# A change to a kernel

A Trainium2 kernel in Tile. Each change is traced through the code before it is run; then its result is given, and at the end why.

## The inputs

From the reference program:

~~~python
D_MODEL = 1024
BATCH = 1
SEQ = 1024
DEPTH = 1
RET_HEADS = 4
RET_DK = 128
RET_DV = 256
RET_CHUNK = 128
GLA_HEADS = 4
GLA_DK = 128
GLA_DV = 256
GLA_RANK = 16
GLA_TAU = 16.0
GLA_LOG_GATE_MIN = -1.0
GLA_CHUNK = 64
SWA_Q_HEADS = 16
SWA_KV_HEADS = 4
SWA_HEAD_DIM = 64
SWA_WINDOW = 128
N_BRANCH = 3
BRANCH_WIDTH = RET_HEADS * RET_DV
D_FF = -(-8 * D_MODEL // (3 * 256)) * 256
NORM_EPS = 1e-6
GN_EPS = 1e-5
IN_SPLITS = (
    RET_HEADS * RET_DK, RET_HEADS * RET_DK, RET_HEADS * RET_DV, RET_HEADS * RET_DV,
    GLA_HEADS * GLA_DK, GLA_HEADS * GLA_DK, GLA_HEADS * GLA_DV, GLA_HEADS * GLA_DV, GLA_RANK,
    SWA_Q_HEADS * SWA_HEAD_DIM, SWA_KV_HEADS * SWA_HEAD_DIM, SWA_KV_HEADS * SWA_HEAD_DIM,
    N_BRANCH * D_MODEL,
)
D_IN = sum(IN_SPLITS)
kernel_name = "hybrid_retnet_gla_swa_gated_block"
_drawn_inputs = setup_inputs
def setup_inputs(seed: int = 0) -> dict:
    key = jax.random.key(seed)
    ks = jax.random.split(key, 17)
    f32 = jnp.float32
    def nrm(k, shape, scale):
        return jax.random.normal(k, shape, f32) * scale
    def gain(k, n):
        return 1.0 + nrm(k, (DEPTH, n), 0.05)
    return {
        'x': nrm(ks[0], (BATCH, SEQ, D_MODEL), 1.0),
        'norm_mix_pre': gain(ks[1], D_MODEL),
        'norm_mix_post': gain(ks[2], D_MODEL),
        'w_in': nrm(ks[3], (DEPTH, D_MODEL, D_IN), D_MODEL ** -0.5),
        'ret_norm_w': gain(ks[4], RET_HEADS * RET_DV),
        'ret_norm_b': nrm(ks[5], (DEPTH, RET_HEADS * RET_DV), 0.02),
        'gla_w_alpha2': nrm(ks[6], (DEPTH, GLA_RANK, GLA_HEADS * GLA_DK), GLA_RANK ** -0.5),
        'gla_b_alpha': nrm(ks[7], (DEPTH, GLA_HEADS * GLA_DK), 0.1),
        'gla_norm_w': gain(ks[8], GLA_HEADS * GLA_DV),
        'attn_sinks': nrm(ks[9], (DEPTH, SWA_Q_HEADS), 0.5),
        'w_branch': nrm(ks[10], (DEPTH, N_BRANCH, BRANCH_WIDTH, D_MODEL), BRANCH_WIDTH ** -0.5),
        'w_out': nrm(ks[11], (DEPTH, D_MODEL, D_MODEL), D_MODEL ** -0.5),
        'norm_ffn_pre': gain(ks[12], D_MODEL),
        'norm_ffn_post': gain(ks[13], D_MODEL),
        'ffn_w_gate': nrm(ks[14], (DEPTH, D_MODEL, D_FF), D_MODEL ** -0.5),
        'ffn_w_up': nrm(ks[15], (DEPTH, D_MODEL, D_FF), D_MODEL ** -0.5),
        'ffn_w_down': nrm(ks[16], (DEPTH, D_FF, D_MODEL), D_FF ** -0.5),
    }
def setup_inputs(seed=0):
    import zlib
    import numpy as np
    out = dict(_drawn_inputs(seed))
    spreads = {}
    factors = {'ret_norm_b': 4.897, 'attn_sinks': 3.247}
    for name, (base, spread) in spreads.items():
        noise = np.random.default_rng([zlib.crc32(name.encode()), seed]).standard_normal(out[name].shape)
        drawn = base * np.exp(spread * noise) if base else spread * noise
        out[name] = __import__('jax').numpy.asarray(drawn.astype(out[name].dtype))
    for name, factor in factors.items():
        out[name] = (out[name] * factor).astype(out[name].dtype)
    return out
~~~

## The kernel

This version passes the check below. Parts that the changes do not touch are left out, as marked.

~~~python
from contextlib import ExitStack
import numpy as np
import concourse.bass as bass
import concourse.tile as tile
from concourse import mybir
from concourse._compat import with_exitstack
F32 = mybir.dt.float32
F32R = mybir.dt.float32r
AF = mybir.ActivationFunctionType
ALU = mybir.AluOpType
PSUM = bass.MemoryType.PSUM
DRAM = bass.MemoryType.DRAM
P = 128
S = 1024
D = 1024
NT = S // P
NK = D // P
H = 4
DK = 128
DV = 256
RANK = 16
W = 128
HQ = 16
HKV = 4
DH = 64
DFF = 2816
NF = DFF // P
MID = 64
EPS = 1e-6
GN_EPS = 1e-5
BIG = 1e30
TH = 512
NB = 18
ND = 45
RQ, RK, RV, RG = 0, 512, 1024, 2048
# ... lines 36 to 61 stand in the diff
    const = ctx.enter_context(tc.tile_pool(name="const", bufs=1))
    small = ctx.enter_context(tc.tile_pool(name="small", bufs=4))
    bp = ctx.enter_context(tc.tile_pool(name="bp", bufs=NB))
    dp = ctx.enter_context(tc.tile_pool(name="dp", bufs=ND))
    dram = ctx.enter_context(tc.tile_pool(name="dram", bufs=1, space=DRAM))
    psp = ctx.enter_context(tc.tile_pool(name="psp", bufs=8, space=PSUM))
    uid = [0]
    def nid():
        uid[0] += 1
        return uid[0]
    def bt(n, dt=F32):
        return bp.tile([P, TH], dt, name=f"{n}_{nid()}", tag="b")
    def br_(n):
        return bt(n, F32R)
    def dt_(n, dt=F32):
        return dp.tile([P, 1024], dt, name=f"{n}_{nid()}", tag="d")
    def bpair(n):
        t = dt_(n, F32R)
        return t[:, :TH], t[:, TH:]
    halves = lambda ap: [ap[:, ch * TH:(ch + 1) * TH] for ch in range(2)]
    def bank(n):
        return psp.tile([P, TH], F32, name=f"{n}_{nid()}", tag="ps")
    def raw_tile():
        return dt_("raw")
    def wt_pair():
        return dt_("wh", F32R), dt_("wl", F32R)
    def sm(n, cols):
        return small.tile([P, cols], F32, name=f"{n}_{nid()}", tag=n)
    def split(hi, lo, src, eng=None):
# ... lines 91 to 100 stand in the diff
        r = sm("rstd", 8)[:, :n]
        po.tensor_scalar(out=r, in0=ms, scalar1=eps, scalar2=None, op0=ALU.add)
        po.tensor_tensor(out=r, in0=r, in1=mhalf[:, :n], op=ALU.pow)
        return r
    def load_fm(wmat, c0):
        raw = raw_tile()
        sp.dma_start(out=raw.rearrange("p (k c) -> p k c", k=NK),
                     in_=wmat[:, c0:c0 + P].rearrange("(k p) c -> p k c", p=P))
        wh, wl = wt_pair()
        split(wh, wl, raw, lo_eng[0])
        return [(wh[:, k * P:(k + 1) * P], wl[:, k * P:(k + 1) * P]) for k in range(NK)]
    def load_tm(wmat, c0):
        res = []
        for half in range(2):
            raw = raw_tile()
            sp.dma_start(out=raw.rearrange("p (k c) -> p k c", k=4),
                         in_=wmat[half * 512:(half + 1) * 512, c0:c0 + 256].rearrange("(k p) c -> p k c", p=P))
            wh, wl = wt_pair()
# ... lines 119 to 121 left out
    def load_sv():
        res = []
        for k0, kn in ((0, 3), (3, 3), (6, 2)):
            raw = raw_tile()
# ... lines 126 to 129 left out
            wh, wl = wt_pair()
            split(wh[:, :kn * NSV], wl[:, :kn * NSV], raw[:, :kn * NSV], po)
            res += [(wh[:, k * NSV:(k + 1) * NSV], wl[:, k * NSV:(k + 1) * NSV]) for k in range(kn)]
        return res
    def load_row(wmat, r0):
        raw = raw_tile()
        sp.dma_start(out=raw, in_=wmat[r0:r0 + P, :])
        res = []
        for ch in range(2):
            a, b = bpair("row")
            split(a, b, raw[:, ch * TH:(ch + 1) * TH])
            res.append((a, b))
        return res
# ... lines 143 to 164 stand in the diff
        assert plan[i] == spec, (plan[i], spec)
        while len(ready) < len(plan) and sum(pairs[s[0]] for s in plan[i:len(ready) + 1]) <= 3:
            kind, m, c0 = plan[len(ready)]
            ready.append(load_sv() if kind == "sv" else (load_fm if kind == "fm" else load_tm)(mats[m], c0))
        at[0] += 1
        ws, ready[i] = ready[i], None
        return ws
    def proj_fm(ws, xs, ths=(0, 1)):
        ps = [bank("pf") for _ in ths]
        last = len(ws) - 1
        for k, ((wh, wl), x2) in enumerate(zip(ws, xs)):
            for p_, th in zip(ps, ths):
                pe.matmul(p_, lhsT=wh, rhs=x2[th][0], start=(k == 0), stop=False)
                pe.matmul(p_, lhsT=wh, rhs=x2[th][1], start=False, stop=False)
            for p_, th in zip(ps, ths):
                pe.matmul(p_, lhsT=wl, rhs=x2[th][0], start=False, stop=(k == last))
        return ps
    def proj_steps(spec, xs, done):
        ws = take(*spec)
        ps = [bank("pf"), bank("pf")]
        for k, ((wh, wl), x2) in enumerate(zip(ws, xs)):
# ... lines 186 to 194 left out
    def run(gen):
        for _ in gen:
            pass
    def mm3(ps, lhs, rhs, start, stop):
        (lh, ll), (rh, rl) = lhs, rhs
        pe.matmul(ps, lhsT=lh, rhs=rh, start=start, stop=False)
        pe.matmul(ps, lhsT=lh, rhs=rl, start=False, stop=False)
        pe.matmul(ps, lhsT=ll, rhs=rh, start=False, stop=stop)
    def proj_tm(ws, xs, th, j, ps):
        t = slice(j * P, (j + 1) * P)
        for k in range(NK):
            hi, lo = xs[k][th]
            mm3(ps, (hi[:, t], lo[:, t]), ws[k], k == 0, k == NK - 1)
    def rows_mm(lhs, rhs, apart=False):
        ps = [bank("pr"), bank("pr")]
# ... lines 210 to 222 left out
    sp.dma_start(out=ident, in_=cst_in[:, C_ID:C_ID + P])
    po.memset(mhalf, -0.5)
    xT = [[None, None] for _ in range(NK)]
# ... lines 226 to 263 left out
    def swa_values(*ts):
        pss = [bank("sv") for _ in ts]
        for k in range(NK):
            for t, ps in zip(ts, pss):
                hi, lo = (z[:, (t % 4) * P:(t % 4 + 1) * P] for z in xT[k][t // 4])
                mm3(ps[:, :NSV], (hi, lo), wsv[k], k == 0, k == NK - 1)
        for t, ps in zip(ts, pss):
            if t % 2 == 0:
                v2 = dt_("vhl", F32R)
                vhl.extend(v2[:, i * TH:(i + 1) * TH].rearrange("p (g c) -> p g c", g=HKV) for i in range(2))
            v = vhl[t]
            split(v[:, :, :DH], v[:, :, DH:], ps[:, :HKV * DH].rearrange("p (g c) -> p g c", g=HKV))
            ve.tensor_copy(out=ga[:, t, :], in_=ps[:, HKV * DH:NSV])
    xns = first_norm(0)
    first_transposes(0, xns)
    wsv = take("sv", "in", 0)
    xns = first_norm(1)
    swa_values(0, 1)
    swa_values(2)
# ... lines 283 to 295 stand in the diff
            for half in range(2):
                a = slice(half * DH, (half + 1) * DH)
                o = slice((1 - half) * DH, (2 - half) * DH)
                kh, kl = dt_("skh", F32R), dt_("skl", F32R)
                for th in range(2):
                    t = slice(th * TH, (th + 1) * TH)
                    split(kh[a, t], kl[a, t], ps[th][a, :])
                ve.tensor_copy(out=kh[o], in_=kh[a])
                ve.tensor_copy(out=kl[o], in_=kl[a])
                keys[kt * 2 + half] = (kh, kl)
        return proj_steps(("fm", "in", SK + kt * P), xT, done)
# ... lines 307 to 317 left out
        return proj_steps(("fm", "in", SQ + (2 * g + ct) * P), xT, done)
    def swa_scores(i):
# ... lines 320 to 327 left out
        bias = biases[g]
# ... lines 329 to 334 left out
        for pr in range(2):
# ... lines 336 to 352 left out
        ve.tensor_tensor(out=es, in0=nm, in1=snk[:, g * 4:g * 4 + 4], op=ALU.add)
        se.activation(out=es, in_=es, func=AF.Exp)
# ... lines 355 to 358 left out
        ve.tensor_tensor(out=es, in0=es, in1=rs, op=ALU.add)
        ve.reciprocal(out=rs, in_=es)
# ... lines 361 to 375 left out
    def swa_out(i, pts):
        g, n = divmod(i, NT)
        ps = bank("so")
# ... lines 379 to 384 left out
        p4 = ps.rearrange("p (i e t) -> p i e t", i=2, e=2)
        for e in range(2):
            dst = oo[0][e * DH:(e + 1) * DH, :, (n % 2) * P:(n % 2 + 1) * P]
# ... lines 388 to 397 left out
        sp.dma_start(out=al[:RANK, :], in_=alpha2)
        a3 = br_("a3")
        ve.tensor_copy(out=a3[:96, :], in_=zero[:96, :])
        se.copy(out=a3[:RANK, :], in_=al[:RANK, :])
        ve.tensor_tensor(out=a3[64:64 + RANK, :], in0=al[:RANK, :], in1=a3[:RANK, :], op=ALU.subtract)
        ve.tensor_copy(out=a3[32:32 + RANK, :], in_=a3[:RANK, :])
        gate_in["a"] = a3
        for th in range(2):
# ... lines 406 to 422 left out
        for th in range(2):
# ... lines 424 to 432 left out
        for th in range(2):
# ... lines 434 to 442 left out
        se.activation(out=end, in_=end, func=AF.Exp)
        se.activation(out=mid, in_=mid, func=AF.Exp)
# ... lines 445 to 447 left out
    def lin_qk(br, h, st):
        q0, k0 = (RQ, RK) if br == 0 else (GQ, GK)
        qf, kf = halves(dt_("qf")), halves(dt_("kf"))
        st["q"], st["k"] = qf, kf
        if br == 0:
            if h == 0:
                decay[0], decay[1] = halves(dt_("pp"))
                sp.dma_start(out=decay[0], in_=cst_in[:, C_PP:C_PP + H * P])
                sp.dma_start(out=decay[1], in_=cst_in[:, C_PM:C_PM + H * P])
            def scaled(dst, z):
                def done(ps):
                    mul = decay[z][:, h * P:(h + 1) * P].unsqueeze(1).broadcast_to([P, 4, P])
                    for th in range(2):
                        ve.tensor_tensor(out=chunked(dst[th]), in0=chunked(ps[th]), in1=mul, op=ALU.mult)
                return done
            done_q, done_k = scaled(qf, 0), scaled(kf, 1)
        else:
            for th in range(2):
                cent = gates_gla[h][0][th]
                se.activation(out=qf[th], in_=cent, func=AF.Exp)
                se.activation(out=kf[th], in_=cent, func=AF.Exp, scale=-1.0)
            def done_q(ps):
                for th in range(2):
                    ve.scalar_tensor_tensor(out=qf[th], in0=ps[th], scalar=DK ** -0.5, in1=qf[th],
                                            op0=ALU.mult, op1=ALU.mult)
            def done_k(ps):
                for th in range(2):
                    ve.tensor_tensor(out=kf[th], in0=ps[th], in1=kf[th], op=ALU.mult)
        yield from proj_steps(("fm", "in", q0 + h * DK), xT, done_q)
        yield from proj_steps(("fm", "in", k0 + h * DK), xT, done_k)
    def lin_scores(br, st):
        qs, ns, as_ = [], [], []
        for th in range(2):
# ... lines 481 to 493 left out
            a3, p3 = chunked(am), chunked(ps)
# ... lines 495 to 510 left out
    def lin_norm(br, y):
        mv = small.tile([P, 4, 2], F32, name=f"mv_{nid()}", tag="mv")
        yj = [y[:, j * DV:(j + 1) * DV] for j in range(4)]
        for j in range(4):
            st = sm("st", 6)
# ... lines 516 to 524 left out
        for j in range(4):
            if br == 0:
                ve.tensor_scalar(out=yj[j], in0=yj[j], scalar1=mv[:, j, 0:1], scalar2=r[:, j:j + 1],
                                 op0=ALU.subtract, op1=ALU.mult)
            else:
                ve.tensor_scalar(out=yj[j], in0=yj[j], scalar1=r[:, j:j + 1], scalar2=None, op0=ALU.mult)
    def lin_out(br, h, th, y, sgs):
        for i in range(2):
            ps = bank("yt")
            for j in range(4):
                pe.transpose(out=ps[:, j * P:(j + 1) * P], in_=y[:, j * DV + i * P:j * DV + (i + 1) * P],
# ... lines 536 to 541 stand in the diff
                ve.tensor_tensor(out=ot, in0=ot, in1=sgs[i, th], op=ALU.mult)
            else:
                ve.scalar_tensor_tensor(out=ot, in0=ps, scalar=vec[:, V_GW + c:V_GW + c + 1],
                                        in1=sgs[i, th], op0=ALU.mult, op1=ALU.mult)
            sp.dma_start(out=oT[br][c][:, th * TH:(th + 1) * TH], in_=ot)
# ... lines 547 to 553 stand in the diff
            vh, vl = dt_("vh", F32R), dt_("vl", F32R)
            for j in range(0, 4, 2):
                ps = bank("v")
                for j2 in range(2):
                    proj_tm(wv, xT, th, j + j2, ps[:, j2 * DV:(j2 + 1) * DV])
                    if j2 == 0:
                        yield
                e = slice(j * DV, (j + 2) * DV)
                split(vh[:, e], vl[:, e], ps)
                if th == 0 and j == 0:
                    st["s"] = lin_scores(br, st)
                st["v"] += [(vh[:, i * DV:(i + 1) * DV], vl[:, i * DV:(i + 1) * DV]) for i in (j, j + 1)]
                yield
    def lin_gates(br, h, st):
        g0 = RG if br == 0 else GG
        sgs = st["g"] = {}
        def silu_to(i):
            def done(ps):
                sgs[i, 0], sgs[i, 1] = halves(dt_("sg"))
                for th in range(2):
                    se.activation(out=sgs[i, th], in_=ps[th], func=AF.Silu)
            return done
        for i in range(2):
            yield from proj_steps(("fm", "in", g0 + h * DV + i * P), xT, silu_to(i))
    def lin_head(br, h, st, steps):
# ... lines 579 to 588 left out
        ys = [dt_("y"), dt_("y")]
        for c0 in range(0, NT, 2):
            pkv = bank("kv")
            po_ = bank("o")
            for c in (c0, c0 + 1):
# ... lines 594 to 599 left out
                if c < NT - 1:
# ... lines 601 to 610 left out
                    ve.scalar_tensor_tensor(out=uhl[1], in0=tmp, scalar=to_mid(c), in1=uhl[0], op0=ALU.mult,
                                            op1=ALU.subtract)
                    if c < NT - 2:
                        u = un
                        po.tensor_scalar(out=u, in0=tmp, scalar1=to_mid(c), scalar2=to_end(c + 1),
                                         op0=ALU.mult, op1=ALU.mult)
                if c == NT - 1:
                    se.copy(out=ys[1][:, 2 * DV:], in_=po_)
                next(steps)
            if c0 < NT - 2:
                se.copy(out=ys[c0 // 4][:, (c0 % 4) * DV:(c0 % 4 + 2) * DV], in_=po_)
# ... lines 622 to 628 stand in the diff
    run(swa_queries(0, 0))
    run(swa_queries(0, 1))
    state = {}
    def swa_fill():
        for g in range(1, HKV):
            if g == 2:
                yield from swa_keys(1)
            for ct in range(2):
                yield from swa_queries(g, ct)
        yield from lin_qk(0, 0, state)
# ... lines 639 to 648 left out
    for s in range(NT * HKV + 3):
        if s < NT * HKV:
            sc[s] = swa_scores(s)
        if 0 <= s - 1 < NT * HKV:
            swa_scale(s - 1, *sc[s - 1])
        if 0 <= s - 2 < NT * HKV:
            pts[s - 2] = swa_probs_t(s - 2, sc.pop(s - 2)[0])
        if s >= 3:
            swa_out(s - 3, pts.pop(s - 3))
        while filled < target[s]:
# ... lines 659 to 690 stand in the diff
        res = []
        for th in range(2):
            o = bpair("o")
            split(*o, raw[:, th * TH:(th + 1) * TH])
            res.append(o)
        return res
    mgd = [None] * NK
    ms_ = [[None, None] for _ in range(NK)]
    wo = []
# ... lines 700 to 706 stand in the diff
            dst = mgd[c][:, th * TH:(th + 1) * TH]
            if bi == 0:
# ... lines 709 to 732 stand in the diff
            if bi == nb - 1 and c == NK - 2:
# ... lines 734 to 743 stand in the diff
    wpost = dt_("wpost")
    sp.dma_start(out=wpost, in_=rows[0:1, :].partition_broadcast(P))
    def sum_sq(srcs, outs):
        ms = sm("ms2", 2)
        for ch in range(2):
            se.activation(out=outs[ch], in_=srcs[ch], func=AF.Square, scale=1.0 / 32.0, accum_out=ms[:, ch:ch + 1])
        r = sm("rr", 1)
        ve.scalar_tensor_tensor(out=r, in0=ms[:, 0:1], scalar=EPS, in1=ms[:, 1:2], op0=ALU.add, op1=ALU.add)
        po.tensor_tensor(out=r, in0=r, in1=mhalf[:, :1], op=ALU.pow)
        return r
# ... lines 754 to 766 left out
        sp.dma_start(out=xt, in_=x[t * P:(t + 1) * P, :])
# ... lines 768 to 773 left out
        sp.dma_start(out=x1d[t], in_=x1)
        xn = dt_("xn")
        ms = sm("ms", 1)
        se.activation(out=xn, in_=x1, func=AF.Square, scale=1.0 / 32.0, accum_out=ms)
        r = rstd_of(ms, 1, EPS)
        ve.tensor_scalar(out=xn, in0=x1, scalar1=r, scalar2=None, op0=ALU.mult)
        return xn
    def out_transpose(t, xn):
        th, ts_ = t // 4, slice((t % 4) * P, (t % 4 + 1) * P)
        if t % 4 == 0:
            for k in range(NK):
                h2f[k][th] = bt("h2f")
        for k0 in range(0, NK, 4):
            ps = bank("h2t")
            for k in range(k0, k0 + 4):
                pe.transpose(out=ps[:, (k - k0) * P:(k - k0 + 1) * P], in_=xn[:, k * P:(k + 1) * P], identity=ident)
# ... lines 790 to 896 stand in the diff
    for t in range(2):
        xns[t] = out_norm(t, pss[t], po)
    for c in range(NK):
        split_merged(c, 1)
    for t in range(2, NT):
        ps, = out_mm((t,))
        if t == 4:
            for t2 in range(3):
# ... lines 905 to 952 stand in the diff
    def down_load(tp, f):
        raw = raw_tile()
        sp.dma_start(out=raw, in_=w_down[f * P:(f + 1) * P, :])
        rf = bt("rf")
        sp.dma_start(out=rf, in_=fT[f][:, tp * TH:(tp + 1) * TH])
        wh, wl = wt_pair()
        split(wh, wl, raw)
        return moving("f", rf), list(zip(halves(wh), halves(wl)))
    def down_mm(ps, fs, ts_, first, last, chs=(0, 1)):
        for i, ((fh, fl), ws) in enumerate(fs):
# ... lines 963 to 969 left out
    blocks = [(tp, list(range(sum(sizes[:i]), sum(sizes[:i + 1])))) for tp in range(2) for i in range(len(sizes))]
    pss, nxt = {}, [down_load(*z) for z in [(blocks[0][0], f) for f in blocks[0][1]]]
    for bi, (tp, fs) in enumerate(blocks):
        cur = nxt
        if bi + 1 < len(blocks):
            nxt = [down_load(blocks[bi + 1][0], f) for f in blocks[bi + 1][1]]
        first, last = fs[0] == 0, fs[-1] == NF - 1
        for j in range(4):
            t = tp * 4 + j
            ts_ = slice(j * P, (j + 1) * P)
# ... lines 980 to 990 left out
            o = [bt("o"), bt("o")]
            r = sum_sq(pss[t], o)
            for ch in range(2):
                cs = slice(ch * TH, (ch + 1) * TH)
                ve.scalar_tensor_tensor(out=o[ch], in0=pss[t][ch], scalar=r, in1=wfp[ch], op0=ALU.mult, op1=ALU.mult)
                (po if t == NT - 1 and ch == 0 else ve).tensor_tensor(out=o[ch], in0=o[ch], in1=xt[:, cs], op=ALU.add)
                sp.dma_start(out=out[t * P:(t + 1) * P, cs], in_=o[ch])
            del pss[t]
def kernel(x, norm_mix_pre, norm_mix_post, w_in, ret_norm_w, ret_norm_b, gla_w_alpha2, gla_b_alpha, gla_norm_w,
           attn_sinks, w_branch, w_out, norm_ffn_pre, norm_ffn_post, ffn_w_gate, ffn_w_up, ffn_w_down):
# ... lines 1001 to 1012 stand in the diff
        "w_out": np.asarray(w_out)[0],
# ... lines 1014 to 1020 stand in the diff
    args = [nc.dram_tensor(k, v.shape, mybir.dt.from_np(v.dtype), kind="ExternalInput").ap()
            for k, v in arrays.items()]
    o = nc.dram_tensor("out_0", (S, D), F32, kind="ExternalOutput").ap()
    with tile.TileContext(nc) as tc:
        block_kernel(tc, *args, o)
    r = run_bass_kernel_spmd(nc, [arrays], core_ids=[0])
    return r.results[0]["out_0"].reshape(1, S, D)
~~~

## The check

Each version is built for the chip and then run in the instruction-level simulator with its race detector on. The run must end, and the outputs must be finite and agree with the reference within bounds. A version can fail by a data race, a semaphore race, a deadlock, NaN or inf, wrong values, a read of memory that it has not written, or a refusal by the build. The simulator fills memory that was never written with NaN and refuses most reads of bytes that still belong to an earlier tile. Tile gives a tile its slot at its first write; tiles of one tag take their slots in the order in which the code first writes them, while other ready work may be reordered; a deadlock over slots is found when the kernel is built.

## Change 1, to the kernel above

~~~diff
--- before.py
+++ after.py
@@ -36,26 +36,25 @@
 GQ, GK, GV, GG, GA = 3072, 3584, 4096, 5120, 6144
 SQ, SK, SV, GATE = 6160, 7184, 7440, 7696
 NSV = HKV * DH + RANK
-C_ID, C_CAUSAL, C_DIST, C_PP, C_PM, C_R = 0, 128, 256, 512, 1024, 1536
-NCONST = 1544
-V_PRE, V_RW, V_RB, V_GW, V_FFN, V_BA = 0, 8, 16, 24, 32, 40
-NVEC = 44
+C_ID, C_DIST, C_PP, C_PM = 0, 128, 384, 896
+NCONST = 1408
+V_PRE, V_RW, V_RB, V_GW, V_FFN, V_BA, V_SNK, V_R, V_CAUSAL = 0, 8, 16, 24, 32, 40, 44, 60, 68
+NVEC = 196
 def constants():
     c = np.zeros((P, NCONST), np.float32)
     i = np.arange(P, dtype=np.float64)
     c[:, C_ID:C_ID + P] = np.eye(P)
-    c[:, C_CAUSAL:C_CAUSAL + P] = i[:, None] <= i[None, :]
     dist = W + i[:, None] - np.arange(2 * W)[None, :]
     c[:, C_DIST:C_DIST + 2 * W] = np.where((dist >= 0) & (dist < W), dist, BIG)
     log_g = np.log1p(-np.exp2(-5.0 - np.arange(H, dtype=np.float32))).astype(np.float64)
     for h in range(H):
         c[:, C_PP + h * P:C_PP + (h + 1) * P] = (np.exp((i - MID) * log_g[h]) * DK ** -0.5)[None, :]
         c[:, C_PM + h * P:C_PM + (h + 1) * P] = np.exp((MID - i) * log_g[h])[None, :]
-        c[:, C_R + h] = np.exp(P * log_g[h])
-    c[:, C_R + H:C_R + 2 * H] = 1.0
-    return c
+    r = np.ones((P, 2 * H), np.float32)
+    r[:, :H] = np.exp(P * log_g)[None, :]
+    return c, r, (i[:, None] <= i[None, :]).astype(np.float32)
 @with_exitstack
-def block_kernel(ctx: ExitStack, tc: tile.TileContext, x, vecs, rows, sinks, alpha2, w_in, w_branch,
+def block_kernel(ctx: ExitStack, tc: tile.TileContext, x, vecs, rows, alpha2, w_in, w_branch,
                  w_out, w_gate, w_up, w_down, cst_in, out):
     nc = tc.nc
     pe, ve, se, po, sp = nc.tensor, nc.vector, nc.scalar, nc.gpsimd, nc.sync
@@ -91,10 +90,8 @@
         se.copy(out=hi, in_=src)
         (eng or ve).tensor_tensor(out=lo, in0=src, in1=hi, op=ALU.subtract)
     ident = const.tile([P, P], F32, name="ident")
-    causal = const.tile([P, P], F32, name="causal")
-    rret = const.tile([P, NCONST - C_R], F32, name="rret")
     vec = const.tile([P, NVEC], F32, name="vec")
-    snk = const.tile([P, HQ], F32, name="snk")
+    causal, rret, snk = vec[:, V_CAUSAL:V_CAUSAL + P], vec[:, V_R:V_R + 2 * H], vec[:, V_SNK:V_SNK + HQ]
     nsnk = const.tile([P, HQ], F32, name="nsnk")
     mhalf = const.tile([P, 8], F32, name="mhalf")
     def rstd_of(ms, n, eps):
@@ -143,22 +140,20 @@
     mats = {"in": w_in, **{("br", b): w_branch[b] for b in range(3)}}
     pairs = {"fm": 1, "tm": 2, "sv": 3}
     branch_order = (2, 0, 1)
+    G_EARLY = (0, 2 * H - 1)
     plan = [("sv", "in", 0)]
     plan += [("fm", "in", SK), ("fm", "in", SQ), ("fm", "in", SQ + P)]
     for g in range(1, HKV):
         if g == 2:
             plan += [("fm", "in", SK + P)]
         plan += [("fm", "in", SQ + (2 * g + ct) * P) for ct in range(2)]
-    for q0, k0, v0, g0 in ((RQ, RK, RV, RG), (GQ, GK, GV, GG)):
-        for h in range(H):
-            plan += [("fm", "in", q0 + h * DK), ("fm", "in", k0 + h * DK), ("tm", "in", v0 + h * DV),
-                     ("fm", "in", g0 + h * DV), ("fm", "in", g0 + h * DV + P)]
-    for br in branch_order:
-        gs = [("fm", "in", GATE + br * D + c * P) for c in range(NK)]
-        bs = [("fm", ("br", br), c * P) for c in range(NK)]
-        plan += gs[:2]
-        for c in range(NK):
-            plan += bs[c:c + 1] + gs[c + 2:c + 3]
+    for i in range(2 * H):
+        br, h = divmod(i, H)
+        q0, k0, v0, g0 = ((RQ, RK, RV, RG), (GQ, GK, GV, GG))[br]
+        plan += [("fm", "in", q0 + h * DK), ("fm", "in", k0 + h * DK), ("tm", "in", v0 + h * DV)]
+        if i in G_EARLY:
+            plan += [("fm", "in", g0 + h * DV), ("fm", "in", g0 + h * DV + P)]
+    plan += [("fm", ("br", br), c * P) for br in branch_order for c in range(NK)]
     ready, at, lo_eng = [], [0], [ve]
     def take(*spec):
         i = at[0]
@@ -283,13 +278,11 @@
     first_transposes(1, xns)
     for t in range(3, NT):
         swa_values(t)
-    sp.dma_start(out=snk, in_=sinks.partition_broadcast(P))
     dist = bt("dist")[:, :2 * W]
-    sp.dma_start(out=dist, in_=cst_in[:, C_DIST:C_DIST + 2 * W])
-    sp.dma_start(out=causal, in_=cst_in[:, C_CAUSAL:C_CAUSAL + P])
-    sp.dma_start(out=rret, in_=cst_in[:, C_R:])
+    po.dma_start(out=dist, in_=cst_in[:, C_DIST:C_DIST + 2 * W])
     po.tensor_scalar(out=nsnk, in0=snk, scalar1=-1.0, scalar2=None, op0=ALU.mult)
     oT = [[dram.tile([P, S], F32, name=f"oT_{b}_{c}") for c in range(NK)] for b in range(3)]
+    oN = [[dram.tile([P, S], F32, name=f"oN_{b}_{c}") for c in range(NK)] for b in range(2)]
     keys, queries, biases = {}, {}, {}
     def swa_keys(kt):
         def done(ps):
@@ -536,6 +529,14 @@
                              identity=ident)
             c = h * 2 + i
             ot = bt("ot")
+            if sgs is None:
+                if br == 0:
+                    se.activation(out=ot, in_=ps, func=AF.Identity,
+                                  scale=vec[:, V_RW + c:V_RW + c + 1], bias=vec[:, V_RB + c:V_RB + c + 1])
+                else:
+                    se.activation(out=ot, in_=ps, func=AF.Copy, scale=vec[:, V_GW + c:V_GW + c + 1])
+                sp.dma_start(out=oN[br][c][:, th * TH:(th + 1) * TH], in_=ot)
+                continue
             if br == 0:
                 se.activation(out=ot, in_=ps, func=AF.Identity,
                               scale=vec[:, V_RW + c:V_RW + c + 1], bias=vec[:, V_RB + c:V_RB + c + 1])
@@ -547,7 +548,7 @@
     def lin_values(br, h, st):
         wv = take("tm", "in", (RV if br == 0 else GV) + h * DV)
         st["v"] = []
-        hg = 4 * br + h - 1
+        hg = 4 * br + h - 2
         for th in range(2):
             if th == 1 and 0 <= hg < H:
                 gates_gla[hg] = gla_gate(hg)
@@ -622,7 +623,7 @@
             if c0 == 2:
                 lin_norm(br, ys[0])
         lin_norm(br, ys[1])
-        return [lambda th=th: lin_out(br, h, th, ys[th], st["g"]) for th in range(2)]
+        return [lambda th=th: lin_out(br, h, th, ys[th], st.get("g")) for th in range(2)]
     gates_gla = {}
     lo_eng[0] = po
     run(swa_keys(0))
@@ -659,32 +660,224 @@
             next(fill)
             filled += 1
     lo_eng[0] = ve
+    KH = NK // 2
+    tsum = {n: [dram.tile([P, 1024], F32, name=f"{n}_{k}") for k in range(KH)] for n in ("t1", "t2", "t3", "t4")}
+    def h_sums(k):
+        (b11, b12), (b21, b22), (t3, t2) = (halves(dt_(n)) for n in ("ha", "hb", "hs"))
+        for o, (hi, lo) in ((b22, xT[k + KH][1]), (b12, xT[k][1]), (b11, xT[k][0]), (b21, xT[k + KH][0])):
+            po.tensor_tensor(out=o, in0=hi, in1=lo, op=ALU.add)
+        po.tensor_tensor(out=t3, in0=b22, in1=b12, op=ALU.subtract)
+        po.tensor_tensor(out=t2, in0=t3, in1=b11, op=ALU.add)
+        po.tensor_tensor(out=b22, in0=b22, in1=t2, op=ALU.subtract)
+        po.tensor_tensor(out=b21, in0=b21, in1=t2, op=ALU.subtract)
+        for n, src in (("t2", t2), ("t3", t3), ("t1", b22), ("t4", b21)):
+            pr = dt_(n, F32R)
+            split(pr[:, :TH], pr[:, TH:], src)
+            sp.dma_start(out=tsum[n][k], in_=pr.bitcast(F32))
     pending = []
     heads = [(0, h) for h in range(H)] + [(1, h) for h in range(H)]
     for i, (br, h) in enumerate(heads):
         if i == 0:
             gla_gate_inputs()
-            nxt = {}
-            pending += lin_head(br, h, state, lin_qk(0, 1, nxt))
-            state = nxt
-            continue
-        if i == 1:
-            for f in pending:
-                f()
-            pending = []
         else:
-            state = {}
-            for n, _ in enumerate(lin_qk(br, h, state)):
-                if n % 4 == 3 and pending:
+            for n, _ in enumerate(lin_values(br, h, state)):
+                if n % 3 == 2 and pending:
                     pending.pop(0)()
-        run(lin_values(br, h, state))
-        pending += lin_head(br, h, state, lin_gates(br, h, state))
-    def branch_gate(br, c):
-        ps = proj_fm(take("fm", "in", GATE + br * D + c * P), xT)
-        gts = halves(dt_("gt"))
-        for th in range(2):
-            se.activation(out=gts[th], in_=ps[th], func=AF.Sigmoid)
-        return gts
+        if 1 <= i <= KH:
+            h_sums(i - 1)
+        nxt = {}
+        steps = lin_qk(*heads[i + 1], nxt) if i + 1 < len(heads) else lin_gates(br, h, state)
+        pending += lin_head(br, h, state, steps)
+        state = nxt
+    def moving(name, src):
+        pr = bpair(name)
+        split(*pr, src)
+        return pr
+    def snap(ps):
+        c = bt("sn")
+        se.copy(out=c, in_=ps)
+        return c
+    class Pairs:
+        def __init__(self, mv, keys, load, out, lead):
+            self.mv, self.keys, self.load, self.out, self.lead = mv, keys, load, out, lead
+            self.raw, self.ops, self.x, self.z, self.sn = {}, {}, {}, {}, {}
+        def fetch(self, upto):
+            for n in self.keys[:upto]:
+                if n not in self.raw:
+                    self.raw[n] = self.load(n)
+        def blocks(self, n):
+            hi, lo = wt_pair()
+            split(hi, lo, self.raw[n][0])
+            self.ops[n] = {"a11": (hi[:, :TH], lo[:, :TH]), "a12": (hi[:, TH:], lo[:, TH:])}
+        def sums(self, n):
+            (a11, a12), (a21, a22) = halves(self.raw[n][0]), halves(self.raw[n][1])
+            ve.tensor_tensor(out=a11, in0=a11, in1=a21, op=ALU.subtract)
+            self.ops[n]["s3"] = moving("s3", a11)
+            ve.tensor_tensor(out=a11, in0=a22, in1=a11, op=ALU.subtract)
+            self.ops[n]["s2"] = moving("s2", a11)
+            ve.tensor_tensor(out=a21, in0=a21, in1=a22, op=ALU.add)
+            ve.tensor_tensor(out=a12, in0=a12, in1=a11, op=ALU.subtract)
+        def split(self, n, name):
+            src = {"s1": self.raw[n][1][:, :TH], "a22": self.raw[n][1][:, TH:], "s4": self.raw[n][0][:, TH:]}
+            if name == "a22":
+                self.ops[n][name] = br_("a22h"), br_("a22l")
+                split(*self.ops[n][name], src[name])
+            else:
+                self.ops[n][name] = moving(name, src[name])
+        def product(self, n, ps, a, b, start):
+            wh, wl = self.ops[n].pop(a)
+            if callable(self.mv[b]):
+                self.mv[b] = self.mv[b]()
+            for k, (hi, lo) in enumerate(self.mv[b]):
+                h, l = wh[:, k * P:(k + 1) * P], wl[:, k * P:(k + 1) * P]
+                pe.matmul(ps, lhsT=h, rhs=hi, start=(start and k == 0), stop=False, skip_group_check=True)
+                pe.matmul(ps, lhsT=h, rhs=lo, start=False, stop=False, skip_group_check=True)
+                pe.matmul(ps, lhsT=l, rhs=hi, start=False, stop=(k == KH - 1), skip_group_check=True)
+        def p1(self, n):
+            self.x[n] = bank("x")
+            self.product(n, self.x[n], "a11", "b11", True)
+            self.sn[n] = [snap(self.x[n])]
+        def p2(self, n):
+            y = bank("y")
+            self.product(n, y, "a12", "b21", True)
+            self.out(n, 0, 0, y, self.sn[n].pop())
+        def p6(self, n):
+            self.product(n, self.x[n], "s2", "t2", False)
+            self.sn[n].append(snap(self.x[n]))
+        def p5(self, n):
+            self.z[n] = bank("z")
+            self.product(n, self.z[n], "s1", "t1", True)
+        def p7(self, n):
+            self.product(n, self.x[n], "s3", "t3", False)
+            self.out(n, 1, 1, self.z[n], snap(self.x[n]))
+        def p4(self, n):
+            self.product(n, self.x[n], "a22", "t4", False)
+            self.out(n, 1, 0, self.x.pop(n), None)
+        def p3(self, n):
+            self.product(n, self.z[n], "s4", "b22", False)
+            self.out(n, 0, 1, self.z.pop(n), self.sn.pop(n).pop())
+            del self.raw[n], self.ops[n]
+        def steps(self):
+            keys, lead = self.keys, self.lead
+            first = keys[:lead]
+            self.fetch(lead)
+            for i, n in enumerate(first):
+                self.blocks(n)
+                self.p1(n)
+                yield
+                self.p2(n)
+                if i == 0:
+                    self.sums(n)
+                yield
+            for i, n in enumerate(first):
+                if i:
+                    self.sums(n)
+                self.p6(n)
+                yield
+            self.fetch(lead + 1)
+            for n in first:
+                self.split(n, "s1")
+                self.p5(n)
+                yield
+            for n in first:
+                self.p7(n)
+                yield
+            if lead < len(keys):
+                self.blocks(keys[lead])
+                self.p1(keys[lead])
+                yield
+            for n in first:
+                self.split(n, "a22")
+                self.p4(n)
+                yield
+            self.fetch(lead + 2)
+            if lead < len(keys):
+                self.p2(keys[lead])
+                yield
+            for i, n in enumerate(first):
+                self.split(n, "s4")
+                if i == len(first) - 1 and lead < len(keys):
+                    self.sums(keys[lead])
+                    self.split(keys[lead], "s1")
+                self.p3(n)
+                yield
+            if lead < len(keys):
+                self.split(keys[lead], "a22")
+                self.split(keys[lead], "s4")
+            for i in range(lead, len(keys)):
+                n, nxt = keys[i], keys[i + 1] if i + 1 < len(keys) else None
+                self.fetch(i + 3)
+                self.p6(n)
+                yield
+                if nxt is not None:
+                    self.blocks(nxt)
+                self.p5(n)
+                yield
+                if nxt is not None:
+                    self.sums(nxt)
+                self.p7(n)
+                yield
+                if nxt is not None:
+                    self.p1(nxt)
+                    self.split(nxt, "s1")
+                    yield
+                self.p4(n)
+                yield
+                if nxt is not None:
+                    self.p2(nxt)
+                    self.split(nxt, "a22")
+                    yield
+                self.p3(n)
+                if nxt is not None:
+                    self.split(nxt, "s4")
+                yield
+    def load_pair(w0, c0, w1, c1):
+        r = raw_tile(), raw_tile()
+        for raw, wmat, c in zip(r, (w0, w1), (c0, c1)):
+            sp.dma_start(out=raw.rearrange("p (k c) -> p k c", k=NK),
+                         in_=wmat[:, c:c + P].rearrange("(k p) c -> p k c", p=P))
+        return r
+    gT = [[dram.tile([P, S], F32, name=f"gT_{b}_{c}") for c in range(NK)] for b in range(3)]
+    gkeys = [(br, 2 * h, None) for i, (br, h) in enumerate(heads) if i not in G_EARLY]
+    gkeys += [(br, c, "gate") for br in branch_order for c in range(0, NK, 2)]
+    gcol = lambda n: (GATE + n[0] * D if n[2] else (RG, GG)[n[0]]) + n[1] * P
+    def gate_load(n):
+        return load_pair(w_in, gcol(n), w_in, gcol(n) + P)
+    def gate_out(n, row, th, ps, add):
+        g = bt("go")
+        src = ps
+        if add is not None:
+            ve.tensor_tensor(out=g, in0=ps, in1=add, op=ALU.add)
+            src = g
+        br, c, gate = n
+        se.activation(out=g, in_=src, func=AF.Sigmoid if gate else AF.Silu)
+        t = slice(th * TH, (th + 1) * TH)
+        if not gate:
+            on = bt("on")
+            sp.dma_start(out=on, in_=oN[br][c + row][:, t])
+            ve.tensor_tensor(out=g, in0=g, in1=on, op=ALU.mult)
+        sp.dma_start(out=(gT if gate else oT)[br][c + row][:, t], in_=g)
+    def moving_from(name):
+        def make():
+            res = []
+            for k in range(KH):
+                pr = dt_(name, F32R)
+                sp.dma_start(out=pr.bitcast(F32), in_=tsum[name][k])
+                res.append((pr[:, :TH], pr[:, TH:]))
+            return res
+        return make
+    mv = {"b11": [xT[k][0] for k in range(KH)], "b21": [xT[k + KH][0] for k in range(KH)],
+          "b22": [xT[k + KH][1] for k in range(KH)]}
+    mv.update({n: moving_from(n) for n in ("t1", "t2", "t3", "t4")})
+    del xT
+    gates = Pairs(mv, gkeys, gate_load, gate_out, 2)
+    for i, _ in enumerate(gates.steps()):
+        if pending:
+            pending.pop(0)()
+        if i == 0:
+            for n in ("t2", "t1", "t3", "t4"):
+                mv[n] = mv[n]()
+    del gates, mv
     def load_o(br, c):
         raw = raw_tile()
         sp.dma_start(out=raw, in_=oT[br][c])
@@ -700,7 +893,10 @@
     def split_merged(c, th):
         ms_[c][th] = bpair("mg")
         split(*ms_[c][th], mgd[c][:, th * TH:(th + 1) * TH])
-    def branch_evac(bi, c, ps, gts):
+    def branch_evac(bi, br, c, ps):
+        gt = dt_("gt")
+        sp.dma_start(out=gt, in_=gT[br][c])
+        gts = halves(gt)
         if bi == 0:
             mgd[c] = dt_("mgd")
         for th in range(2):
@@ -709,24 +905,18 @@
                 ve.tensor_tensor(out=dst, in0=ps[th], in1=gts[th], op=ALU.mult)
             else:
                 ve.tensor_tensor(out=gts[th], in0=ps[th], in1=gts[th], op=ALU.mult)
-                (ve if bi == 2 else po).tensor_tensor(out=dst, in0=dst, in1=gts[th], op=ALU.add)
+                ve.tensor_tensor(out=dst, in0=dst, in1=gts[th], op=ALU.add)
     nb = len(branch_order)
-    gates = [branch_gate(branch_order[0], 0)]
-    os_ = [load_o(branch_order[0], c) for c in range(4)]
-    for f in pending:
-        f()
-    os_ += [load_o(branch_order[0], c) for c in range(4, NK)]
-    gates.append(branch_gate(branch_order[0], 1))
+    os_ = [load_o(branch_order[0], c) for c in range(NK)]
     for bi, br in enumerate(branch_order):
+        nxt = []
         for c in range(NK):
             ps = proj_fm(take("fm", ("br", br), c * P), os_)
-            if c == NK - 1 and bi < nb - 1:
-                nxt = [load_o(branch_order[bi + 1], c2) for c2 in range(4)]
+            if bi < nb - 1 and c >= NK - 4:
+                nxt.append(load_o(branch_order[bi + 1], len(nxt)))
             if c == NK - 1 and bi == nb - 1:
                 wo += [load_row(w_out, k * P) for k in range(2, 4)]
-            branch_evac(bi, c, ps, gates.pop(0))
-            if c + 2 < NK:
-                gates.append(branch_gate(br, c + 2))
+            branch_evac(bi, br, c, ps)
             if bi == nb - 1 and c == NK - 3:
                 for c2 in range(NK - 2):
                     split_merged(c2, 0)
@@ -734,10 +924,7 @@
                 split_merged(c, 0)
                 wo += [load_row(w_out, k * P) for k in range(2)]
         if bi < nb - 1:
-            nbr = branch_order[bi + 1]
-            gates.append(branch_gate(nbr, 0))
-            os_ = nxt + [load_o(nbr, c2) for c2 in range(4, NK)]
-            gates.append(branch_gate(nbr, 1))
+            os_ = nxt + [load_o(branch_order[bi + 1], c2) for c2 in range(len(nxt), NK)]
     split_merged(NK - 1, 0)
     wo += [load_row(w_out, k * P) for k in range(4, NK)]
     x1d = [dram.tile([P, D], F32, name=f"x1_{t}") for t in range(NT)]
@@ -790,107 +977,51 @@
             for k in range(k0, k0 + 4):
                 src = ps[:, (k - k0) * P:(k - k0 + 1) * P]
                 g = vec[:, V_FFN + k:V_FFN + k + 1]
-                if k0 == 0:
-                    se.activation(out=h2f[k][th][:, ts_], in_=src, func=AF.Copy, scale=g)
-                else:
-                    ve.tensor_scalar(out=h2f[k][th][:, ts_], in0=src, scalar1=g, scalar2=None, op0=ALU.mult)
-    def moving(name, src):
-        pr = bpair(name)
-        split(*pr, src)
-        return pr
-    KH = NK // 2
-    mv = {n: [None] * KH for n in ("b11", "b21", "b22", "t1", "t2", "t3", "t4")}
-    def moving_half0():
+                se.activation(out=h2f[k][th][:, ts_], in_=src, func=AF.Copy, scale=g)
+    tsums = []
+    def h2_block(kk, th):
+        return lambda: [moving("b", h2f[k][th]) for k in kk]
+    def h2_t2():
+        res = []
         for k in range(KH):
-            mv["b11"][k] = moving("b11", h2f[k][0])
-        for k in range(KH):
-            mv["b21"][k] = moving("b21", h2f[k + KH][0])
-    def moving_half1():
-        sums = {}
-        for k in range(KH):
-            b11, b12, b21, b22 = h2f[k][0], h2f[k][1], h2f[k + KH][0], h2f[k + KH][1]
             t3, t2 = halves(dt_("t32"))
-            ve.tensor_tensor(out=t3, in0=b22, in1=b12, op=ALU.subtract)
-            ve.tensor_tensor(out=t2, in0=t3, in1=b11, op=ALU.add)
-            mv["t2"][k] = moving("t2", t2)
-            sums[k] = t3, t2
-        for k in range(KH):
-            b21, b22 = h2f[k + KH][0], h2f[k + KH][1]
-            t3, t2 = sums[k]
+            ve.tensor_tensor(out=t3, in0=h2f[k + KH][1], in1=h2f[k][1], op=ALU.subtract)
+            ve.tensor_tensor(out=t2, in0=t3, in1=h2f[k][0], op=ALU.add)
+            res.append(moving("t2", t2))
+            tsums.append((t3, t2))
+        return res
+    def h2_t1():
+        res = []
+        for k, (t3, t2) in enumerate(tsums):
+            b21, b22 = h2f[k + KH]
             ve.tensor_tensor(out=b21, in0=b21, in1=t2, op=ALU.subtract)
             ve.tensor_tensor(out=t2, in0=b22, in1=t2, op=ALU.subtract)
-            mv["t1"][k] = moving("t1", t2)
-        for k in range(KH):
-            mv["t3"][k] = moving("t3", sums[k][0])
-        for k in range(KH):
-            mv["t4"][k] = moving("t4", h2f[k + KH][0])
-        for k in range(KH):
-            mv["b22"][k] = moving("b22", h2f[k + KH][1])
+            res.append(moving("t1", t2))
+        return res
+    lower, upper = range(KH), range(KH, NK)
+    mv = {"b11": h2_block(lower, 0), "b21": h2_block(upper, 0), "b22": h2_block(upper, 1), "t2": h2_t2, "t1": h2_t1,
+          "t3": lambda: [moving("t3", t3) for t3, _ in tsums], "t4": h2_block(upper, 0)}
     fT = [dram.tile([P, S], F32, name=f"fT_{f}") for f in range(NF)]
-    rw, st8, bk, fo = {}, {}, {}, {}
-    def up_load(f):
-        rw[f] = raw_tile(), raw_tile()
-        for r, wmat in zip(rw[f], (w_gate, w_up)):
-            sp.dma_start(out=r.rearrange("p (k c) -> p k c", k=NK),
-                         in_=wmat[:, f * P:(f + 1) * P].rearrange("(k p) c -> p k c", p=P))
-    def up_blocks(f):
-        hi, lo = wt_pair()
-        split(hi, lo, rw[f][0])
-        st8[f] = {"a11": (hi[:, :TH], lo[:, :TH]), "a12": (hi[:, TH:], lo[:, TH:])}
-    def up_sums(f):
-        (a11, a12), (a21, a22) = halves(rw[f][0]), halves(rw[f][1])
-        s1, s2, s3, s4 = bt("s1"), bt("s2"), bt("s3"), bt("s4")
-        ve.tensor_tensor(out=s3, in0=a11, in1=a21, op=ALU.subtract)
-        ve.tensor_tensor(out=s2, in0=a22, in1=s3, op=ALU.subtract)
-        ve.tensor_tensor(out=s1, in0=a21, in1=a22, op=ALU.add)
-        ve.tensor_tensor(out=s4, in0=a12, in1=s2, op=ALU.subtract)
-        rw[f] = {"s1": s1, "s2": s2, "s3": s3, "s4": s4, "a22": a22}
-    def up_split(f, *names):
-        for n in names:
-            st8[f][n] = moving(n, rw[f][n])
-    def product(f, name, ps, a, b, start):
-        (wh, wl), bs = st8[f].pop(a), mv[b]
-        for k in range(KH):
-            h, l = wh[:, k * P:(k + 1) * P], wl[:, k * P:(k + 1) * P]
-            pe.matmul(ps, lhsT=h, rhs=bs[k][0], start=(start and k == 0), stop=False, skip_group_check=True)
-            pe.matmul(ps, lhsT=h, rhs=bs[k][1], start=False, stop=False, skip_group_check=True)
-            pe.matmul(ps, lhsT=l, rhs=bs[k][0], start=False, stop=(k == KH - 1), skip_group_check=True)
-    def snap(f, ps):
-        c = bt("sn")
-        se.copy(out=c, in_=ps)
-        return c
-    def up_p1(f):
-        bk[f] = {"x": bank("x")}
-        product(f, "p1", bk[f]["x"], "a11", "b11", True)
-        bk[f]["s1"] = snap(f, bk[f]["x"])
-    def up_p2(f):
-        y = bank("y")
-        product(f, "p2", y, "a12", "b21", True)
-        fo[f] = halves(dt_("fo"))
-        ve.tensor_tensor(out=fo[f][0], in0=y, in1=bk[f].pop("s1"), op=ALU.add)
-        se.activation(out=fo[f][0], in_=fo[f][0], func=AF.Silu)
-    def up_p6(f):
-        product(f, "p6", bk[f]["x"], "s2", "t2", False)
-        bk[f]["s2"] = snap(f, bk[f]["x"])
-    def up_p5(f):
-        bk[f]["z"] = bank("z")
-        product(f, "p5", bk[f]["z"], "s1", "t1", True)
-    def up_p7(f):
-        product(f, "p7", bk[f]["x"], "s3", "t3", False)
-        c = snap(f, bk[f]["x"])
-        ve.tensor_tensor(out=c, in0=bk[f]["z"], in1=c, op=ALU.add)
-        bk[f]["c22"] = c
-    def up_p4(f):
-        product(f, "p4", bk[f]["x"], "a22", "t4", False)
-        ve.tensor_tensor(out=fo[f][0], in0=bk[f]["x"], in1=fo[f][0], op=ALU.mult)
-        sp.dma_start(out=fT[f][:, :TH], in_=fo[f][0])
-    def up_p3(f):
-        product(f, "p3", bk[f]["z"], "s4", "b22", False)
-        ve.tensor_tensor(out=fo[f][1], in0=bk[f]["z"], in1=bk[f]["s2"], op=ALU.add)
-        se.activation(out=fo[f][1], in_=fo[f][1], func=AF.Silu)
-        ve.tensor_tensor(out=fo[f][1], in0=bk[f]["c22"], in1=fo[f][1], op=ALU.mult)
-        sp.dma_start(out=fT[f][:, TH:], in_=fo[f][1])
-        del bk[f], fo[f], rw[f], st8[f]
+    fo = {}
+    def up_out(f, row, th, ps, add):
+        if f not in fo:
+            fo[f] = halves(dt_("fo"))
+        o = fo[f][th]
+        if row == 0:
+            ve.tensor_tensor(out=o, in0=ps, in1=add, op=ALU.add)
+            se.activation(out=o, in_=o, func=AF.Silu)
+            if th == 0:
+                return
+            ps = fo.pop(f, None) and fc.pop(f)
+        elif th == 1:
+            fc[f] = add
+            ve.tensor_tensor(out=add, in0=ps, in1=add, op=ALU.add)
+            return
+        ve.tensor_tensor(out=o, in0=ps, in1=o, op=ALU.mult)
+        sp.dma_start(out=fT[f][:, th * TH:(th + 1) * TH], in_=o)
+    fc = {}
+    up = Pairs(mv, list(range(NF)), lambda f: load_pair(w_gate, f * P, w_up, f * P), up_out, 3)
+    ups = up.steps()
     h2f = [[None, None] for _ in range(NK)]
     xns = {}
     pss = out_mm((0, 1))
@@ -905,48 +1036,23 @@
                 out_transpose(t2, xns.pop(t2))
         if t == 5:
             out_transpose(3, xns.pop(3))
-            moving_half0()
+            up.fetch(1)
+            mv["b11"] = mv["b11"]()
+            mv["b21"] = mv["b21"]()
         if t == 6:
-            up_load(0)
+            up.fetch(2)
             out_transpose(4, xns.pop(4))
         if t == 7:
-            up_load(1)
-            up_blocks(0)
+            up.fetch(3)
             out_transpose(5, xns.pop(5))
         xns[t] = out_norm(t, ps, po if t < NT - 1 else ve)
-    up_p1(0)
+    next(ups)
     out_transpose(6, xns.pop(6))
-    up_p2(0)
-    up_blocks(1)
+    next(ups)
+    next(ups)
     out_transpose(7, xns.pop(7))
-    up_p1(1)
-    moving_half1()
-    up_sums(0)
-    up_split(0, "s2", "s1", "s3", "a22", "s4")
-    up_p2(1)
-    for f in range(NF):
-        nxt = f + 1 < NF
-        if f + 2 < NF:
-            up_load(f + 2)
-        if nxt and f:
-            up_blocks(f + 1)
-        up_p6(f)
-        if nxt:
-            up_sums(f + 1)
-        up_p5(f)
-        if nxt:
-            up_split(f + 1, "s2", "s1")
-        up_p7(f)
-        if nxt and f:
-            up_p1(f + 1)
-        if nxt:
-            up_split(f + 1, "s3", "a22")
-        up_p4(f)
-        if nxt and f:
-            up_p2(f + 1)
-        if nxt:
-            up_split(f + 1, "s4")
-        up_p3(f)
+    run(ups)
+    del up, ups, mv
     wfp = halves(dt_("wfp"))
     for ch in range(2):
         sp.dma_start(out=wfp[ch], in_=rows[1:2, ch * TH:(ch + 1) * TH].partition_broadcast(P))
@@ -1001,12 +1107,13 @@
     import concourse.bacc as bacc
     from concourse.bass_utils import run_bass_kernel_spmd
     col = lambda a: np.asarray(a).reshape(-1, P).T
+    cst, r_end, causal = constants()
     arrays = {
         "x": np.asarray(x)[0],
         "vecs": np.concatenate([col(norm_mix_pre), col(ret_norm_w), col(ret_norm_b), col(gla_norm_w),
-                                col(norm_ffn_pre), col(gla_b_alpha)], axis=1),
+                                col(norm_ffn_pre), col(gla_b_alpha),
+                                np.broadcast_to(np.asarray(attn_sinks), (P, HQ)), r_end, causal], axis=1),
         "rows": np.concatenate([np.asarray(norm_mix_post), np.asarray(norm_ffn_post)], axis=0),
-        "sinks": np.asarray(attn_sinks)[0],
         "alpha2": np.asarray(gla_w_alpha2)[0],
         "w_in": np.asarray(w_in)[0],
         "w_branch": np.asarray(w_branch)[0],
@@ -1014,7 +1121,7 @@
         "w_gate": np.asarray(ffn_w_gate)[0],
         "w_up": np.asarray(ffn_w_up)[0],
         "w_down": np.asarray(ffn_w_down)[0],
-        "cst_in": constants(),
+        "cst_in": cst,
     }
     arrays = {f"in_{k}": np.ascontiguousarray(v) for k, v in arrays.items()}
     nc = bacc.Bacc("TRN2", target_bir_lowering=False, num_devices=1, dynamic_dma_scratch_size=4096)
~~~

### Trace

1. Hunks in order.
   - Constants: `NCONST` 1408, `NVEC` 196. `causal`, `rret` and `snk` become views of `vec`.
   - `plan` is reordered, with gates only for `G_EARLY`. `dist` loads on the gpsimd queue; `oN` DRAM tiles are new.
   - `lin_out` gets a branch for `sgs is None`, and `hg` is shifted by one.
   - `h_sums`/`tsum`, class `Pairs`, a gate phase writing `gT`/`oT`, and a `branch_evac` that reads `gT`.
   - The up projection moves to `Pairs` with lead 3. Tags touched: "d" (45), "b" (18), "ps" (8).

2. Constants. `vecs` has 8·5+4 = 44 columns, then 16, 8 and 128, ending at 60, 68 and 196, which matches `V_SNK`, `V_R`, `V_CAUSAL` and `NVEC`. In `cst_in`: 128+256 = 384, +512 = 896, +512 = 1408. `np.asarray(attn_sinks)` is (1,16) and broadcasts to (128,16). `const` per partition: the old small tiles held 512+32+64+176 = 784 bytes; the new `vec` is 784. The load of `vec` is in a left-out line; the name and width variables are unchanged in the shown lines.

3. Plan against takes. The fill takes head 0's q, k, v, g, g (partly left out), as before. At i=0 the steps are `lin_qk(0,1)`; i=1 takes v of head 1, then q, k of head 2; i=7 takes v, then `lin_gates(1,3)`. The plan gives q, k, v per head, with g, g for indices 0 and 7. They match, and then 24 branch entries meet `take("fm", ("br", br), c * P)`.

4. Is `gates_gla[h]` present when `lin_qk(1,h)` reads it? `lin_qk(1,0)` runs inside head 3's `lin_head`. `hg = 4*br + h - 2` makes gate 0 at i=2, gate 1 at i=3, gate 3 at i=5, and gate 3 is read at i=6. Each is made a head early.

5. Pending. `lin_values` yields 8 times (two th, two j, two each); `n % 3 == 2` hits n=2 and 5, so both closures of the previous head run. Head 7's two stay for the gate phase. Each closure keeps its own `st`; `st.get("g")` is None for heads 1 to 6, which write `oN`. Heads 0 and 7 write `oT`. `gkeys` covers exactly heads 1 to 6, with c = 2h and rows c, c+1, the same `c = h * 2 + i`. Every `oN` read has a writer before it.

6. Algebra. `sums`: s3=a11-a21, s2=a22-s3, s1=a21+a22, s4=a12-s2, all in place. a11 is read by `blocks` before; a22 is never overwritten. `h_sums`: t3=b22-b12, t2=t3+b11, then b22-t2 = b12-b11 = t1, and b21-t2 as a negated t4. Bank x holds p1, +p6, +p7 and then +p4, giving C11's part, U2, C22's part and C21 in turn. Bank z holds p5, then +p3; with the U2 snapshot it gives C12. Signs agree. `self.sn` is pushed in p1, popped in p2, pushed in p6 and popped in p3.

7. PSUM bits. Only the first product on a bank passes `start`; later ones accumulate. The Trainium skill (PSUM page) says only TensorE changes has_written, so the interleaved `se.copy` snapshots leave it alone. The dependency on each snapshot separates engines in one bank. Banks with lead 3: 3 x + 3 z + next x = 7; p2's y is the eighth at most, and by then the p4 calls have ended three x.

8. `up_out`. p2: `fo[f][0]` = silu. p7: `fc[f]` = U3+p5. p4: multiplies bank x by half 0 and stores. p3: half 1 = z+U2, silu; `fo.pop(f, None) and fc.pop(f)` is the second value, since a list of two is truthy; then multiply and store. `o` was bound before the pop. Correct.

9. Late movings. `b11`, `b21` are built at t=5, after transposes 0 to 3. `h2_t2` first runs in p6(0), after `out_transpose(7)`: `next(ups)` three times covers p1(0), p2(0), p1(1). `h2_t1` turns `h2f[k+4][0]` into t4 before the "t4" lambda runs in p4, and leaves half 1 for b22. Good.

10. "d" slots, gate phase. Taking each `xT` entry as one pair tile (its allocation is left out): b11, b21, b22 = 12; prefetched branch weights 2 pairs = 4; head 7's ys and sg = 4; raws 4; blocks 2: 26. The first pop ends ys[0]: 25; t loads +16 = 41. p2 ends the blocks (39), sums +2 = 41, and the second pop drops to 38. Steady trip: 32 + raws 4 + s1..s4 4 = 40; p6 gives 39, blocks 41, p5 40, sums 42, p7 41, s1 42. Under 45.

11. "d" slots, up phase. At t=6: wo 16, wpost 1, merged 8, b 8, raws 4, xns about 1, plus about 3 in `out_norm`: 41. At t=7 `out_mm` ends 24 before the third fetch. Lead part: raws 6, b 8, fo 3, s3 3, t32 4, t2 4 = 28; fetch 30; t1 with s1 35; t3 peak 38 before t32 ends. At b22: all movings 28, raws 7, fo 4, s4 1 = 40. Steady state peaks near 40. No cycle here.

12. "b" slots. 16 `h2f` tiles are live while sn of p1(0), p1(1) and p1(2) are taken one at a time, each ended by its p2: 17 of 18. Three snapshots coexist only after `h2_t2` has ended the eight lower tiles. `a22h/a22l` come later still. In the gate phase sn, go, on, ot and a22 stay well below 18.

13. "d" in the linear heads. Scores and gates are left out, so no total forms. Against the old order: qf, kf replace sg during `lin_head`; ys stay two tiles into `lin_values`, while sg is gone and the most gate sets alive falls by one. `h_sums` takes 3 plus a passing pair after wv's four end. Head 0 already used the pattern of `lin_qk` beside `lin_head`. A shortage is not shown.

14. Python scope. Inside methods, `split(...)` resolves to the enclosing function, not to the method `Pairs.split`. `del xT` of a captured name is legal, and no later call reads it: remaining closures only transpose ys. `mv` is the same dict as `self.mv`.

15. Operands. GpSimd touches only SBUF in `h_sums`. VectorE adds take one PSUM input and one SBUF snapshot. `dist` on the gpsimd queue has equal dtypes. `sp.dma_start(out=pr.bitcast(F32), in_=tsum[name][k])` fills a float32r tile by DMA. Does it cast? The Trainium skill (DMA page) makes a float32r destination a cast, gpsimd only; the bitcast makes both sides float32, so it does not. Could a builder check want a rounding producer for a float32r matmul operand? The bytes were rounded by `split` before `tsum` stored them, so values are right; the Trainium skill does not say whether such a check exists. This remains open.

16. DRAM order. `tsum`, `oN`, `gT`, `oT` are pool tiles, written before their reads in program order, so dependencies are tracked with semaphores. `branch_evac` reads `gT[br][c]` after the whole gate phase, with both halves and both rows written (18 keys: 6 + 12).

17. Weighing: algebra, slots and order close. The riskiest new access is the bitcast reload of `tsum`; `split(pr[:, :TH], pr[:, TH:], src)` supplies its rounded bytes. The remaining doubt is a builder refusal there or a slot shortage in unseen head lines. A pass is the likelier forecast.

Verdict before the run: it passes the check (chance of passing: 80 in 100).

### Result

The version passed the check. It also gave the right result on a Trainium2 chip.

## Why change 1 passed

A near version deadlocked:

~~~text
DeadlockException: Deadlock detected!
Tile wl_1343_8508 (needed by I-8510, InstTensorTensor from kernel.py::91) is waiting for a slot of tag 'd' of pool 'dp' (bufs=45); all of that tag's slots are held by hT_25_149, hT_26_153, hT_27_157, hT_28_161, hT_29_165, hT_30_169, hT_31_173, hT_32_177, hT_72_360, hT_74_368, hT_76_376, hT_78_384, on_1280_8227, on_1281_8228, on_1284_8235, on_1285_8236, on_1330_8429, on_1331_8430, raw_1282_8231, raw_1283_8232, raw_1286_8239, raw_1287_8240, raw_1332_8433, raw_1333_8434, t1_1300_8286, t1_1301_8288, t1_1302_8290, t1_1303_8292, t2_1296_8278, t2_1297_8280, t2_1298_8282, t2_1299_8284, t3_1304_8294, t [cut]
[cut]
~~~

From that version to this one:

~~~diff
--- before.py
+++ after.py
@@ -720,5 +720,9 @@
         def split(self, n, name):
             src = {"s1": self.raw[n][1][:, :TH], "a22": self.raw[n][1][:, TH:], "s4": self.raw[n][0][:, TH:]}
-            self.ops[n][name] = moving(name, src[name])
+            if name == "a22":
+                self.ops[n][name] = br_("a22h"), br_("a22l")
+                split(*self.ops[n][name], src[name])
+            else:
+                self.ops[n][name] = moving(name, src[name])
         def product(self, n, ps, a, b, start):
             wh, wl = self.ops[n].pop(a)
@@ -838,10 +842,5 @@
     gkeys += [(br, c, "gate") for br in branch_order for c in range(0, NK, 2)]
     gcol = lambda n: (GATE + n[0] * D if n[2] else (RG, GG)[n[0]]) + n[1] * P
-    norms = {}
     def gate_load(n):
-        if not n[2]:
-            norms[n] = [dt_("on"), dt_("on")]
-            for row in range(2):
-                sp.dma_start(out=norms[n][row], in_=oN[n[0]][n[1] + row])
         return load_pair(w_in, gcol(n), w_in, gcol(n) + P)
     def gate_out(n, row, th, ps, add):
@@ -855,5 +854,7 @@
         t = slice(th * TH, (th + 1) * TH)
         if not gate:
-            ve.tensor_tensor(out=g, in0=g, in1=norms[n][row][:, t], op=ALU.mult)
+            on = bt("on")
+            sp.dma_start(out=on, in_=oN[br][c + row][:, t])
+            ve.tensor_tensor(out=g, in0=g, in1=on, op=ALU.mult)
         sp.dma_start(out=(gT if gate else oT)[br][c + row][:, t], in_=g)
     def moving_from(name):
~~~

The near version stopped on pool tag `d` (45 slots) in the gate phase, when `self.blocks(keys[lead])` takes the third key's weights.

In the near version, `gate_load` took `norms[n] = [dt_("on"), dt_("on")]` for each ungated key. Its message prints 12 `hT`, 6 `on`, 6 `raw`, and four each of `t1` and `t2`. The cut part likely holds the rest of `t3`, four `t4`, two prefetched weight pairs and the new `wh`. That gives 12+6+6+16+4+1 = 45, so `wl_1343_8508` finds no slot. Only later steps such as p4 and p3 could free one, but the `a22` and `s4` tiles that they need are first written after `wl`.

In the passing version `on = bt("on")` lives briefly in tag `b`, and the norms are read only in `gate_out`. The same point counts 12+16+4+6+2 = 40. `self.ops[n][name] = br_("a22h"), br_("a22l")` keeps the a22 operands out of `d` as well; no printed run isolates that line.

The rule, from the stated Tile behaviour and the message: tiles of one tag get slots in first-write order, so live tiles plus the next one must fit the tag's `bufs` when every step that could free a slot needs that next tile or one first written after it.

The trace in hindsight. The forecast was right. Step 10 decided it, though it skipped the place where the near version stopped, the third key's blocks after `self.fetch(lead + 1)`: 38 held, 40 with the pair, which is below the steady peak of 42 that it did count. Step 10's steady "raws 4" holds if a raw slot ends at its last split. If it lasts until `del self.raw[n], self.ops[n]`, `self.fetch(i + 3)` makes six raws and the peak 44 instead of 42, still under 45. Its guess of 12 `xT` tiles is confirmed by the 12 `hT` names. Step 13 rested on left-out lines, and step 17 ranked the `tsum` bitcast above slots. The pass settles both doubts: no builder refusal and no shortage in the linear heads.

To carry over. When a change adds long-lived prefetched tiles to a shared tag, count the live tiles of that tag at each first write, including the lead-in where most keys are open. Load operands used once at their use, or from a tag with room.
